# A change to a kernel

A Trainium2 kernel in Tile. Each change is traced through the code before it is run; then its result is given, and at the end why.

## The inputs

From the reference program:

~~~python
D_MODEL = 1024
BATCH = 1
SEQ = 256
DEPTH = 2
DN_HEADS = 8
DN_DK = 128
DN_DV = 128
DN_CONV = 4
DN_CHUNK = 64
SB_HEADS = 8
SB_DH = 64
SB_BLOCK = 128
D_FF = 3584
N_EXPERTS = 8
TOP_K = 2
MOE_BLOCK = 128
EPS = 1e-6
N_DENSE = (DEPTH + 1) // 2
N_MOE = DEPTH // 2
N_BRANCH = 2
DN_QK = DN_HEADS * DN_DK
DN_V = DN_HEADS * DN_DV
SB_W = SB_HEADS * SB_DH
_WIDTHS = (2 * DN_QK + DN_V, DN_V, DN_HEADS, DN_HEADS, SB_W, SB_W, SB_W, N_BRANCH * D_MODEL)
IN_COLS = sum(_WIDTHS)
SPLIT_AT = tuple(int(s) for s in np.cumsum(_WIDTHS)[:-1])
kernel_name = "hybrid_deltanet_stickbreaking_moe_adaln"
_drawn_inputs = setup_inputs
def setup_inputs(seed: int = 0) -> dict:
    key = jax.random.key(seed)
    ks = jax.random.split(key, 26)
    f32 = jnp.float32
    def nrm(k, shape, scale):
        return jax.random.normal(k, shape, f32) * scale
    L = DEPTH
    dt = jnp.exp(jax.random.uniform(ks[9], (L, DN_HEADS), f32, math.log(1e-3), math.log(1e-1)))
    return {
        "x": nrm(ks[0], (BATCH, SEQ, D_MODEL), 1.0),
        "c": nrm(ks[1], (BATCH, D_MODEL), 1.0),
        "ada_w": nrm(ks[2], (L, D_MODEL, 6 * D_MODEL), 0.5 * D_MODEL ** -0.5),
        "ada_b": nrm(ks[3], (L, 6 * D_MODEL), 0.02),
        "norm_mix": 1.0 + nrm(ks[4], (L, D_MODEL), 0.05),
        "norm_ffn": 1.0 + nrm(ks[5], (L, D_MODEL), 0.05),
        "w_in": nrm(ks[6], (L, D_MODEL, IN_COLS), D_MODEL ** -0.5),
        "conv_w": nrm(ks[7], (L, DN_CONV, 2 * DN_QK + DN_V), DN_CONV ** -0.5),
        "dn_a_log": jnp.log(jax.random.uniform(ks[8], (L, DN_HEADS), f32, 1.0, 16.0)),
        "dn_dt_bias": dt + jnp.log(-jnp.expm1(-dt)),
        "dn_out_norm": 1.0 + nrm(ks[10], (L, DN_DV), 0.05),
        "w_up_dn": nrm(ks[11], (L, DN_V, D_MODEL), DN_V ** -0.5),
        "w_up_sb": nrm(ks[12], (L, SB_W, D_MODEL), SB_W ** -0.5),
        "w_out": nrm(ks[13], (L, D_MODEL, D_MODEL), D_MODEL ** -0.5),
        "ffn_w1": nrm(ks[14], (N_DENSE, D_MODEL, D_FF), D_MODEL ** -0.5),
        "ffn_w3": nrm(ks[15], (N_DENSE, D_MODEL, D_FF), D_MODEL ** -0.5),
        "ffn_w2": nrm(ks[16], (N_DENSE, D_FF, D_MODEL), D_FF ** -0.5),
        "router_w": nrm(ks[17], (N_MOE, D_MODEL, N_EXPERTS), D_MODEL ** -0.5),
        "router_b": nrm(ks[18], (N_MOE, N_EXPERTS), 0.01),
        "moe_w1": nrm(ks[19], (N_MOE, N_EXPERTS, D_MODEL, D_FF), D_MODEL ** -0.5),
        "moe_w3": nrm(ks[20], (N_MOE, N_EXPERTS, D_MODEL, D_FF), D_MODEL ** -0.5),
        "moe_w2": nrm(ks[21], (N_MOE, N_EXPERTS, D_FF, D_MODEL), D_FF ** -0.5),
        "final_norm": 1.0 + nrm(ks[22], (D_MODEL,), 0.05),
    }
def setup_inputs(seed=0):
    import zlib
    import numpy as np
    out = dict(_drawn_inputs(seed))
    spreads = {}
    factors = {'norm_mix': 2.989, 'dn_out_norm': 5.083, 'router_b': 32.734, 'norm_ffn': 4.529}
    for name, (base, spread) in spreads.items():
        noise = np.random.default_rng([zlib.crc32(name.encode()), seed]).standard_normal(out[name].shape)
        drawn = base * np.exp(spread * noise) if base else spread * noise
        out[name] = __import__('jax').numpy.asarray(drawn.astype(out[name].dtype))
    for name, factor in factors.items():
        out[name] = (out[name] * factor).astype(out[name].dtype)
    return out
~~~

## The kernel

This version passes the check below. Parts that the changes do not touch are left out, as marked.

~~~python
from collections import deque
from contextlib import ExitStack, contextmanager
from itertools import chain
import numpy as np
import concourse.bass as bass
import concourse.tile as tile
from concourse import mybir
from concourse._compat import with_exitstack
F32 = mybir.dt.float32
F32R = mybir.dt.float32r
BF16 = mybir.dt.bfloat16
I32 = mybir.dt.int32
U32 = mybir.dt.uint32
AF = mybir.ActivationFunctionType
ALU = mybir.AluOpType
AX = mybir.AxisListType
P = 128
S = 256
D = 1024
KC = D // P
H = 8
HP = H // 2
CH = 64
NCH = S // CH
DEPTH = 2
DFF = 3584
NE = 8
SBH = 8
SBD = 64
EPS = 1e-6
NEG = -1e30
C_K, C_V, C_Z, C_BA, C_SQ, C_SK, C_SV, C_GD, C_GS = 1024, 2048, 3072, 4096, 4112, 4624, 5136, 5648, 6672
CST = {}
def constants():
    cols, at = [], 0
    def put(name, a):
        nonlocal at
        CST[name] = (at, at + a.shape[1])
        at += a.shape[1]
        cols.append(a.astype(np.float32))
# ... lines 41 to 54 left out
    tri = np.where(p < j, 0.0, NEG)
    put("mask", np.concatenate([tri, np.zeros((P, P)), tri], axis=1))
    return np.ascontiguousarray(np.concatenate(cols, axis=1))
_CST = constants()
@with_exitstack
def trunk_kernel(
    ctx: ExitStack,
    tc: tile.TileContext,
    x_in, c_in, ada_w, ada_b, norm_mix, norm_ffn, w_in, conv_w, dn_a_log, dn_dt_bias, dn_out_norm,
    w_up_dn, w_up_sb, w_out, ffn_w1, ffn_w3, ffn_w2, router_w, router_b, moe_w1, moe_w3, moe_w2,
    final_norm, cst_in, out, tap=lambda name, ap: None, stop=None,
):
    nc = tc.nc
    V, A, G, T = nc.vector, nc.scalar, nc.gpsimd, nc.tensor
    pc = ctx.enter_context(tc.tile_pool(name="pc", bufs=1))
    pw = ctx.enter_context(tc.tile_pool(name="pw", bufs=1))
    fixed = dict(raw=3, sm=28)
    phase_m = dict(hi=3, lo=3, r8=4, r4=2, f8=6, f4=6, t2=6, i2=5, s2=4, t2r=1)
    banks_m = dict(g=2, s=2, a=3, v=1)
    phase_f = dict(raw2=3, hi=6, lo=6, r8=2, f4=4, t2=4, t2r=4)
    phase_b = dict(raw2=2, hi=5, lo=5, r8=4, f8=1, f4=4, t2=5, t2r=4, xn=2, pe=4, pte=2)
    pools = dict(raw=pw, sm=pc)
    bufs = dict(fixed)
    uid = [0]
    def mk(tag, shape, dt=F32):
        uid[0] += 1
        import sys
        fr=sys._getframe(1)
        while fr.f_code.co_name in ('bank','sm'): fr=fr.f_back
        return pools[tag].tile(shape, dt, tag=tag, name=f"{tag}_{fr.f_code.co_name}{fr.f_lineno}_{uid[0]}", bufs=bufs[tag])
    @contextmanager
    def phase(name, tags, banks):
        with (
            tc.tile_pool(name=name, bufs=1) as pool,
            tc.tile_pool(name=name + "p", bufs=1, space=bass.MemoryType.PSUM) as pp,
        ):
            for t, n in tags.items():
                pools[t], bufs[t] = pool, n
            for t, n in banks.items():
                pools[t], bufs[t] = pp, n
            yield
        for t in tags:
            del pools[t]
    def bank(tag):
        return mk(tag, [P, 512])
    def sm(shape, dt=F32):
        n = int(np.prod(shape[1:]))
        t = mk("sm", [P, 16], dt)
        r = t[:, :n]
        if len(shape) == 3:
            r = r.rearrange("p (a b) -> p a b", b=shape[2])
        return r
    kept = CST["kept"][1]
    cst = pc.tile([P, kept], F32, tag="cst", name="cst")
    nc.scalar.dma_start(cst, cst_in[:, 0:kept])
    C = {k: cst[:, a:b] for k, (a, b) in CST.items() if b <= kept}
    ident = C["ident"]
    ones = pc.tile([P, P], F32, tag="ones", name="ones")
    G.memset(ones, 1.0)
    identb = pc.tile([P, P], BF16, tag="identb", name="identb")
    maskb = pc.tile([P, 3 * P], BF16, tag="maskb", name="maskb")
    A.copy(identb, ident)
    x = pc.tile([P, 2, D], F32, tag="x", name="x")
    nc.scalar.dma_start(x, x_in[0].rearrange("(b p) d -> p b d", p=P))
    cols = [pc.tile([P, 80], F32, tag=f"cols{l}", name=f"cols{l}") for l in range(DEPTH)]
    convc = [pc.tile([P, 4, 24], F32, tag=f"conv{l}", name=f"conv{l}") for l in range(DEPTH)]
    csil = pc.tile([P, KC], F32, tag="csil", name="csil")
    hrow = pc.tile([P, 2, 2 * H], F32, tag="hrow", name="hrow")
    def setup():
        mask = mk("t2", [P, 512])[:, : 3 * P]
        nc.scalar.dma_start(mask, cst_in[:, kept : kept + 3 * P])
        A.copy(maskb, mask)
        for l in range(DEPTH):
            rows = mk("t2", [P, 512])[:, :P]
            G.memset(rows, 0.0)
            nc.scalar.dma_start(rows[0:48, :], ada_b[l].rearrange("(r p) -> r p", p=P))
            nc.scalar.dma_start(rows[48:56, :], norm_mix[l].rearrange("(r p) -> r p", p=P))
            nc.scalar.dma_start(rows[56:64, :], norm_ffn[l].rearrange("(r p) -> r p", p=P))
            nc.scalar.dma_start(rows[64:65, :], dn_out_norm[l : l + 1, :])
            if l == 0:
                nc.scalar.dma_start(rows[65:73, :], c_in[0].rearrange("(r p) -> r p", p=P))
            rows2 = mk("t2", [P, 512])[:, :P]
            G.memset(rows2, 0.0)
            nc.scalar.dma_start(rows2[0:96, :], conv_w[l].rearrange("j (r p) -> (j r) p", p=P))
            ps = bank("a")
            T.transpose(ps[:, 0:P], rows, ident)
            T.transpose(ps[:, P : 2 * P], rows2, ident)
            V.tensor_copy(cols[l], ps[:, 0:80])
            V.tensor_copy(convc[l], ps[:, P : P + 96].rearrange("p (j r) -> p j r", r=24))
        A.activation(csil, cols[0][:, 65:73], AF.Silu)
        for l in range(DEPTH):
            nc.scalar.dma_start(hrow[:, l, 0:H], dn_dt_bias[l : l + 1, :].partition_broadcast(P))
            nc.scalar.dma_start(hrow[:, l, H : 2 * H], dn_a_log[l : l + 1, :].partition_broadcast(P))
    modc = [pc.tile([P, 48], F32, tag=f"mod{l}", name=f"mod{l}") for l in range(DEPTH)]
    def ada_unit(l, m, acc, q):
        raw = mk("raw", [P, 2048])
        rv = raw.rearrange("p (k n) -> p k n", n=D)
        nc.sync.dma_start(
            rv, ada_w[l, 256 * q : 256 * q + 256, m * D : (m + 1) * D].rearrange("(k p) n -> p k n", p=P)
        )
        for k in range(2):
            s = csil[:, 2 * q + k : 2 * q + k + 1]
            if q == 0 and k == 0:
                V.tensor_scalar(acc, rv[:, k, :], s, None, ALU.mult)
            else:
                V.scalar_tensor_tensor(acc, rv[:, k, :], s, acc, ALU.mult, ALU.add)
    def ada_end(l, m, acc):
        ps = bank("a")
        for j in range(KC):
            T.matmul(ps[:, j : j + 1], acc[:, j * P : (j + 1) * P], ones[:, 0:1], start=True, stop=True)
        V.tensor_add(modc[l][:, m * KC : (m + 1) * KC], ps[:, 0:KC], cols[l][:, m * KC : (m + 1) * KC])
    ada_todo = []
    def ada_queue(l, mods):
        for m in mods:
            acc = []
            for q in range(4):
                def unit(l=l, m=m, q=q, acc=acc):
                    if q == 0:
                        acc.append(mk("f4", [P, D]))
                    ada_unit(l, m, acc[0], q)
                    if q == 3:
                        ada_end(l, m, acc[0])
                ada_todo.append(unit)
    def ada_tick(n=1):
        for _ in range(n):
            if ada_todo:
                ada_todo.pop(0)()
    awc = [pc.tile([P, 2, KC], F32, tag=f"aw{l}", name=f"aw{l}") for l in range(DEPTH)]
    def rsqrt(v, shape):
        n = int(np.prod(shape[1:]))
        y, a, b = sm([P, n]), sm([P, n]), sm([P, n])
        V.tensor_scalar(y.bitcast(I32), v.bitcast(I32), -0.5, 1597463007.0, ALU.mult, ALU.add)
        for _ in range(3):
            V.tensor_mul(a, y, y)
            V.scalar_tensor_tensor(b, a, -0.5, v, ALU.mult, ALU.mult)
            V.scalar_tensor_tensor(y, b, 1.5, y, ALU.add, ALU.mult)
        return y
    turn = [0]
    def load(src, kc, n):
        turn[0] += 1
        raw = mk("raw2" if "raw2" in pools and turn[0] % 2 else "raw", [P, 2048])
        rv = raw[:, : kc * n].rearrange("p (k n) -> p k n", n=n)
        nc.sync.dma_start(rv, src)
        return rv
    def split(part, kc, n):
        hi = mk("hi", [P, 1024], F32R)
        lo = mk("lo", [P, 1024], F32R)
        hv = hi[:, : kc * n].rearrange("p (k n) -> p k n", n=n)
        lv = lo[:, : kc * n].rearrange("p (k n) -> p k n", n=n)
        A.copy(hv, part)
        V.tensor_sub(lv, part, hv.bitcast(F32))
        return hv, lv
    pieces = deque()
    def fill(n):
        for _ in range(n):
            while pieces and next(pieces[0], pieces) is pieces:
                pieces.popleft()
    def drain(gens):
        for g in gens:
            for _ in g:
                pass
    def until(g):
        while g in pieces:
            fill(1)
    def gemm_t(src, kc, n, act, each):
        xh, xl = act
        rv = load(src.rearrange("(k p) n -> p k n", p=P), kc, n)
        for b0 in range(n // 256):
            ps = bank("g")
            pv = ps.rearrange("p (b t) -> p b t", t=S)
            for b in range(2):
                cb = 2 * b0 + b
                hv, lv = split(rv[:, :, cb * P : (cb + 1) * P], kc, P)
                for k in range(kc):
                    T.matmul(pv[:, b, :], hv[:, k, :], xh[:, k, :], start=(k == 0), stop=False)
                    T.matmul(pv[:, b, :], hv[:, k, :], xl[:, k, :], start=False, stop=False)
                for k in range(kc):
                    T.matmul(pv[:, b, :], lv[:, k, :], xh[:, k, :], start=False, stop=(k == kc - 1))
                if b == 0:
                    yield
            each(b0, pv)
            yield
    def gemm_n(src, act, each):
        xh, xl = act
        rv = load(src.rearrange("(k p) n -> p k n", p=P), KC, 256)
        parts = [split(rv[:, 4 * q : 4 * q + 4, :], 4, 256) for q in range(2)]
        ps = bank("g")
        pv = ps.rearrange("p (b t) -> p b t", t=256)
        for b in range(2):
            w = slice(b * P, (b + 1) * P)
            for q, (hv, lv) in enumerate(parts):
                for i in range(4):
                    k = 4 * q + i
                    T.matmul(pv[:, b, :], xh[:, k, w], hv[:, i, :], start=(k == 0), stop=False)
                    T.matmul(pv[:, b, :], xl[:, k, w], hv[:, i, :], start=False, stop=False)
                for i in range(4):
                    k = 4 * q + i
                    T.matmul(pv[:, b, :], xh[:, k, w], lv[:, i, :], start=False, stop=(k == KC - 1))
            if b == 0:
                yield
        each(pv)
        yield
    def xnorm():
        ss = sm([P, 2])
        for b in range(2):
            junk = mk("f4", [P, D])
            A.activation(junk, x[:, b, :], AF.Square, accum_out=ss[:, b : b + 1])
        v = sm([P, 2])
        V.tensor_scalar(v, ss, 1.0 / D, EPS, ALU.mult, ALU.add)
        return rsqrt(v, [P, 2])
    def normed(l, first):
        m_sh, m_sc = (0, 1) if first else (3, 4)
        w0 = 48 if first else 56
        aw = awc[l][:, 0 if first else 1]
        V.scalar_tensor_tensor(
            aw, modc[l][:, m_sc * KC : (m_sc + 1) * KC], 1.0, cols[l][:, w0 : w0 + KC], ALU.add, ALU.mult
        )
        r = xnorm()
        hh = mk("r8", [P, KC, S], F32R)
        hl = mk("r8", [P, KC, S], F32R)
        xn = []
        for b in range(2):
            t = mk("f4", [P, D])
            V.tensor_scalar(t, x[:, b, :], r[:, b : b + 1], None, ALU.mult)
            xn.append(t)
        for g in range(KC // 2):
            ps = bank("a")
            pv = ps.rearrange("p (k t) -> p k t", t=S)
            for k in range(2):
                for b in range(2):
                    kc = 2 * g + k
                    T.transpose(pv[:, k, b * P : (b + 1) * P], xn[b][:, kc * P : (kc + 1) * P], ident)
            h32 = mk("t2", [P, 512]).rearrange("p (k t) -> p k t", t=S)
            for k in range(2):
                kc = 2 * g + k
                V.tensor_scalar(
                    h32[:, k, :], pv[:, k, :], aw[:, kc : kc + 1],
                    modc[l][:, m_sh * KC + kc : m_sh * KC + kc + 1], ALU.mult, ALU.add,
                )
            A.copy(hh[:, 2 * g : 2 * g + 2, :], h32)
            V.tensor_sub(hl[:, 2 * g : 2 * g + 2, :], h32, hh[:, 2 * g : 2 * g + 2, :].bitcast(F32))
        return (hh, hl), xn
    def gate_rows(l, m):
        gt = mk("f4", [P, D])
        for j in range(2):
            ps = bank("a")
            for i in range(4):
                kc = 4 * j + i
                dg = mk("t2", [P, 512])[:, :P]
                V.tensor_scalar(dg, ident, modc[l][:, m * KC + kc : m * KC + kc + 1], None, ALU.mult)
                T.matmul(ps[:, i * P : (i + 1) * P], ones, dg, start=True, stop=True)
            A.copy(gt[:, j * 512 : (j + 1) * 512], ps)
        return gt
    def mixer(l, act):
        wl = w_in[l]
        hh, hl = act
        bav = mk("t2", [P, 512])[:, : KC * 16].rearrange("p (k n) -> p k n", n=16)
        nc.scalar.dma_start(bav, wl[:, C_BA : C_BA + 16].rearrange("(k p) n -> p k n", p=P))
        bh, bl = (t.rearrange("p (k n) -> p k n", n=16) for t in mk("t2r", [P, 2, KC * 16], F32R).unbind(1)) \
            if False else [
                t[:, i].rearrange("p (k n) -> p k n", n=16)
                for t in [mk("t2r", [P, 2, KC * 16], F32R)] for i in range(2)
            ]
        A.copy(bh, bav)
        V.tensor_sub(bl, bav, bh.bitcast(F32))
        ps = bank("a")
        pba = ps[:, 0:32].rearrange("p (b n) -> p b n", n=16)
        for b in range(2):
            w = slice(b * P, (b + 1) * P)
            for k in range(KC):
                T.matmul(pba[:, b, :], hh[:, k, w], bh[:, k, :], start=(k == 0), stop=False)
                T.matmul(pba[:, b, :], hh[:, k, w], bl[:, k, :], start=False, stop=False)
                T.matmul(pba[:, b, :], hl[:, k, w], bh[:, k, :], start=False, stop=(k == KC - 1))
        bg = pc.tile([P, 2, 16], F32, tag="bg", name=f"bg{l}")
        e0, e1, e2 = sm([P, 2, H]), sm([P, 2, H]), sm([P, 2, H])
        A.activation(e0, pba[:, :, 0:H], AF.Exp, scale=-1.0)
        V.tensor_scalar(e0, e0, 1.0, None, ALU.add)
        V.reciprocal(bg[:, :, 0:H], e0)
        nega = sm([P, H])
        A.activation(nega, hrow[:, l, H : 2 * H], AF.Exp)
        V.tensor_tensor(e1, pba[:, :, H : 2 * H], hrow[:, l, 0:H].unsqueeze(1).broadcast_to([P, 2, H]), ALU.add)
        A.activation(e2, e1, AF.Abs)
        A.activation(e2, e2, AF.Exp, scale=-1.0)
        A.activation(e2, e2, AF.Ln, bias=1.0)
        V.scalar_tensor_tensor(e1, e1, 0.0, e2, ALU.max, ALU.add)
        V.scalar_tensor_tensor(
            bg[:, :, H : 2 * H], e1, -1.0, nega.unsqueeze(1).broadcast_to([P, 2, H]), ALU.mult, ALU.mult
        )
        hs = pc.tile([P, 6, HP, NCH], F32, tag="hs", name=f"hs{l}")
        pks = [bank("a")[:, 0:24].rearrange("p (k q n) -> p k q n", n=2, q=HP) for _ in range(2)]
        for n in range(NCH):
            pk = pks[n % 2]
            r = slice((n % 2) * CH, (n % 2) * CH + CH)
            for hp in range(2):
                o = slice(hp * CH, hp * CH + CH)
                bsl = bg[r, n // 2, hp : H : 2]
                gsl = bg[r, n // 2, H + hp : 2 * H : 2]
# ... lines 352 to 356 left out
        beta, gc, gl = hs[:, 0], hs[:, 1], hs[:, 2]
# ... lines 358 to 385 left out
        elast = pc.tile([P, NCH, H], F32, tag="elast", name=f"elast{l}")
# ... lines 387 to 389 left out
        A.activation(df, df, AF.Exp, scale=-1.0)
# ... lines 391 to 421 left out
        def natural(ct):
            ps = bank("v")
            pn = ps.rearrange("p (n d) -> p n d", d=P)
            for n in range(NCH):
                T.transpose(pn[:, n, :], ct[:, n].rearrange("p h c -> p (h c)"), ident)
            return pn
# ... lines 428 to 446 left out
        def on_q(p, pv):
            ct = qT[:, p]
            conv(pv, 2 * p, ct)
            rq = inv_norm(ct)
            V.tensor_scalar(rqs[:, p], rq, float(P**-0.5), None, ALU.mult)
        def on_v(p, pv):
            ct = mk("t2", [P, NCH, 2, CH])
            conv(pv, 16 + 2 * p, ct)
            pn = natural(ct)
            V.tensor_tensor(vb[:, p], pn, beta[:, p].unsqueeze(2).broadcast_to([P, NCH, P]), ALU.mult)
# ... lines 457 to 459 left out
        def proj(base, u, each):
            yield from gemm_t(wl[:, base + 256 * u : base + 256 * u + 256], KC, 256, act, lambda _, pv: each(u, pv))
        def z_unit(u):
            yield from proj(C_Z, u, lambda u, pv: A.activation(zs[:, 2 * u : 2 * u + 2, :], pv, AF.Silu))
            ada_tick()
# ... lines 465 to 471 left out
        def sk_unit(u):
            yield from proj(C_SK, u, lambda u, pv: A.copy(late["sqk"][:, 4 + 2 * u : 6 + 2 * u, :], pv))
        def sv_unit(u):
            yield from gemm_n(wl[:, C_SV + 256 * u : C_SV + 256 * u + 256], act,
                              lambda pv: A.copy(sv[:, :, 256 * u : 256 * u + 256], pv))
# ... lines 477 to 482 left out
        qk = mk("f4", [P, HP * NCH, CH])
        def inner(f, src, dec, dst):
            pv = bank("a").rearrange("p (i e) -> p i e", e=CH)
            for i in range(8):
# ... lines 487 to 586 left out
        def up_sb_unit(u):
            def each(b0, pv):
                ms = late["ms"][:, 4 * u + 2 * b0 : 4 * u + 2 * b0 + 2, :]
                V.scalar_tensor_tensor(ms, ms, 1.0, pv, ALU.add, ALU.mult)
            yield from gemm_t(w_up_sb[l][:, 512 * u : 512 * u + 512], 4, 512, (oh, ol), each)
            ada_tick()
# ... lines 593 to 604 left out
        for _ in range(6):
# ... lines 606 to 608 left out
        for _ in range(12):
# ... lines 610 to 683 left out
        for u in range(4):
            def on_dn(_, pv, u=u):
                w = slice(2 * u, 2 * u + 2)
                V.scalar_tensor_tensor(gd[:, w, :], gd[:, w, :], 1.0, pv, ALU.add, ALU.mult)
                V.tensor_add(ms[:, w, :], ms[:, w, :], gd[:, w, :])
                A.activation(mh[:, w, :], ms[:, w, :], AF.Copy, scale=0.5)
                V.scalar_tensor_tensor(
                    ml[:, w, :], ms[:, w, :], 0.5, mh[:, w, :].bitcast(F32), ALU.mult, ALU.subtract
                )
            drain([gemm_t(w_up_dn[l][:, 256 * u : 256 * u + 256], KC, 256, (th, tl), on_dn)])
            ada_tick()
        tap(f"mh{l}", mh.bitcast(F32))
        gt = gate_rows(l, 2)
        for u in range(4):
            def on_out(pv, u=u):
                w = slice(256 * u, 256 * u + 256)
                t = mk("t2", [P, 2, 256])
                V.tensor_tensor(t, pv, gt[:, w].unsqueeze(1).broadcast_to([P, 2, 256]), ALU.mult)
                V.tensor_add(x[:, :, w], x[:, :, w], t)
            drain([gemm_n(w_out[l][:, 256 * u : 256 * u + 256], (mh, ml), on_out)])
            ada_tick()
        tap(f"xm{l}", x)
    def ffn(l, j, act):
        acc = [[bank("a") for _ in range(2)] for _ in range(2)]
        NF = DFF // 256
        for f in range(NF):
            w = slice(256 * f, 256 * f + 256)
            sl = mk("t2", [P, 2, S])
            drain([gemm_t(ffn_w1[j][:, w], KC, 256, act, lambda _, pv: A.activation(sl, pv, AF.Silu))])
            gh = mk("t2r", [P, 512], F32R).rearrange("p (k t) -> p k t", t=S)
            gl = mk("t2r", [P, 512], F32R).rearrange("p (k t) -> p k t", t=S)
            def on3(_, pv):
                V.tensor_mul(sl, sl, pv)
                A.copy(gh, sl)
                V.tensor_sub(gl, sl, gh.bitcast(F32))
            drain([gemm_t(ffn_w3[j][:, w], KC, 256, act, on3)])
            rv = load(ffn_w2[j][w, :].rearrange("(k p) n -> p k n", p=P), 2, D)
            for k in range(2):
                hv, lv = split(rv[:, k : k + 1, :], 1, D)
                for b in range(2):
                    tw = slice(b * P, (b + 1) * P)
                    for nb in range(2):
                        nw = slice(512 * nb, 512 * nb + 512)
                        first, last = f == 0 and k == 0, f == NF - 1 and k == 1
                        T.matmul(acc[b][nb], gh[:, k, tw], hv[:, 0, nw], start=first, stop=False)
                        T.matmul(acc[b][nb], gh[:, k, tw], lv[:, 0, nw], start=False, stop=False)
                        T.matmul(acc[b][nb], gl[:, k, tw], hv[:, 0, nw], start=False, stop=last)
            ada_tick(2)
        gt = gate_rows(l, 5)
        for b in range(2):
            for nb in range(2):
                nw = slice(512 * nb, 512 * nb + 512)
                t = mk("t2", [P, 512])
                V.tensor_mul(t, acc[b][nb], gt[:, nw])
                V.tensor_add(x[:, b, nw], x[:, b, nw], t)
        tap(f"xf{l}", x)
    def route(j, act):
        hh, hl = act
        raw = mk("t2", [P, 512])
        rw = raw[:, : KC * NE].rearrange("p (k n) -> p k n", n=NE)
        nc.scalar.dma_start(rw, router_w[j].rearrange("(k p) n -> p k n", p=P))
        rb = pc.tile([P, NE], F32, tag="rb", name="rb")
        nc.scalar.dma_start(rb, router_b[j : j + 1, :].partition_broadcast(P))
        rh = mk("t2r", [P, 512], F32R)[:, : KC * NE].rearrange("p (k n) -> p k n", n=NE)
        rl = mk("t2r", [P, 512], F32R)[:, : KC * NE].rearrange("p (k n) -> p k n", n=NE)
        A.copy(rh, rw)
        V.tensor_sub(rl, rw, rh.bitcast(F32))
        ps = bank("a")
        pg = ps[:, 0 : 2 * NE].rearrange("p (b n) -> p b n", n=NE)
        for b in range(2):
            w = slice(b * P, (b + 1) * P)
            for k in range(KC):
                T.matmul(pg[:, b, :], hh[:, k, w], rh[:, k, :], start=(k == 0), stop=False)
                T.matmul(pg[:, b, :], hh[:, k, w], rl[:, k, :], start=False, stop=False)
                T.matmul(pg[:, b, :], hl[:, k, w], rh[:, k, :], start=False, stop=(k == KC - 1))
        rt = pc.tile([P, 6, 2, NE], F32, tag="rt", name="rt")
        lg, oa, wt, pos, tmp = (rt[:, i] for i in range(5))
        V.tensor_tensor(lg, pg, rb.unsqueeze(1).broadcast_to([P, 2, NE]), ALU.add)
        m8, i8 = sm([P, 2, NE]), sm([P, 2, NE], U32)
        for b in range(2):
            V.max(m8[:, b, :], lg[:, b, :])
            V.max_index(i8[:, b, :], m8[:, b, :], lg[:, b, :])
        top = sm([P, 2, 2])
        V.tensor_copy(top, i8[:, :, 0:2])
        wgt = sm([P, 2, 2])
        V.tensor_sub(wgt, m8[:, :, 0:2], m8[:, :, 0:1].broadcast_to([P, 2, 2]))
        A.activation(wgt, wgt, AF.Exp)
        den = sm([P, 2])
        V.tensor_reduce(den, wgt, AX.X, ALU.add)
        V.reciprocal(den, den)
        V.tensor_tensor(wgt, wgt, den.unsqueeze(2).broadcast_to([P, 2, 2]), ALU.mult)
        io = C["iota"][:, 0:NE]
        for b in range(2):
            V.tensor_scalar(oa[:, b, :], io, top[:, b, 0:1], None, ALU.is_equal)
            V.tensor_scalar(tmp[:, b, :], io, top[:, b, 1:2], None, ALU.is_equal)
            V.tensor_scalar(wt[:, b, :], oa[:, b, :], wgt[:, b, 0:1], None, ALU.mult)
            V.scalar_tensor_tensor(wt[:, b, :], tmp[:, b, :], wgt[:, b, 1:2], wt[:, b, :], ALU.mult, ALU.add)
        V.tensor_add(oa, oa, tmp)
        ps = bank("a")
        T.matmul(ps[:, 0:NE], C["before"], oa[:, 0, :], start=True, stop=True)
        T.matmul(ps[:, NE : 2 * NE], C["before"], oa[:, 1, :], start=True, stop=False)
        T.matmul(ps[:, NE : 2 * NE], ones, oa[:, 0, :], start=False, stop=True)
        V.tensor_copy(pos, ps[:, 0 : 2 * NE].rearrange("p (b n) -> p b n", n=NE))
        ps = bank("a")
        T.matmul(ps[:, 0:NE], ones, oa[:, 0, :], start=True, stop=False)
        T.matmul(ps[:, 0:NE], ones, oa[:, 1, :], start=False, stop=True)
        most = pc.tile([P, 1], F32, tag="most", name="most")
        mosti = pc.tile([P, 1], I32, tag="mosti", name="mosti")
        V.tensor_reduce(most, ps[:, 0:NE], AX.X, ALU.max)
        V.tensor_copy(mosti, most)
        return oa, wt, pos, mosti
    def experts(l, j, xnh, xnl, oa, wt, pos, fm, fresh):
        pes = {}
        def gather(e0):
# ... lines 798 to 807 left out
            for g in range(KC // 2):
                ps = bank("a")
                pv = ps.rearrange("p (k t) -> p k t", t=2 * P)
                for k in range(2):
                    kc = 2 * g + k
                    n = 0
                    for b in range(2):
                        for src in (xnh, xnl):
                            T.matmul(
                                pv[:, k, :], src[:, b, kc * P : (kc + 1) * P],
                                pe[:, b].rearrange("p e s -> p (e s)"),
                                start=(n == 0), stop=(n == 3),
                            )
                            n += 1
                h32 = mk("t2", [P, 512]).rearrange("p (k t) -> p k t", t=2 * P)
                for k in range(2):
                    kc = 2 * g + k
                    V.tensor_scalar(
                        h32[:, k, :], pv[:, k, :], awc[l][:, 1, kc : kc + 1],
                        modc[l][:, 3 * KC + kc : 3 * KC + kc + 1], ALU.mult, ALU.add,
                    )
                A.copy(gh[:, 2 * g : 2 * g + 2, :], h32)
                V.tensor_sub(gl[:, 2 * g : 2 * g + 2, :], h32, gh[:, 2 * g : 2 * g + 2, :].bitcast(F32))
            return gh, gl
        def halves(src, kc, n):
            rv = load(src.rearrange("(k p) n -> p k n", p=P), kc, n)
            for i in range(2):
                yield split(rv[:, i * kc // 2 : (i + 1) * kc // 2, :], kc // 2, n)
        def up(wsrc, xh, xl):
            ps = bank("g")
            for u in range(2):
                for i, (hv, lv) in enumerate(halves(wsrc[512 * u : 512 * u + 512, :], 4, 512)):
                    k0 = 4 * u + 2 * i
                    for k in range(2):
# ... lines 842 to 846 left out
        NF = DFF // 512
# ... lines 848 to 873 left out
        def turned(s1):
# ... lines 875 to 881 left out
            return gh, gl
        def down(e, f, gh, gl):
            ye = st[e][2]
            for u in range(2):
                r0 = 512 * f + 256 * u
                for i, (hv, lv) in enumerate(halves(moe_w2[j, e][r0 : r0 + 256, :], 2, D)):
                    kk = 2 * u + i
                    gs = slice(kk * P, (kk + 1) * P)
                    first, last = f == 0 and kk == 0, f == NF - 1 and kk == 3
                    for nb in range(2):
                        nw = slice(512 * nb, 512 * nb + 512)
                        T.matmul(ye[nb], gh[:, gs], hv[:, 0, nw], start=first, stop=False)
                        T.matmul(ye[nb], gl[:, gs], hv[:, 0, nw], start=False, stop=False)
                    for nb in range(2):
                        nw = slice(512 * nb, 512 * nb + 512)
                        T.matmul(ye[nb], gh[:, gs], lv[:, 0, nw], start=False, stop=last)
        def finish(e):
            pte, ws, ye = st.pop(e)
            yh = mk("f4", [P, D], F32R)
            yl = mk("f4", [P, D], F32R)
            for nb in range(2):
                nw = slice(512 * nb, 512 * nb + 512)
                A.activation(yh[:, nw], ye[nb], AF.Copy, scale=ws)
                V.scalar_tensor_tensor(yl[:, nw], ye[nb], ws, yh[:, nw].bitcast(F32), ALU.mult, ALU.subtract)
            for b in range(2):
                for nb in range(2):
                    nw = slice(512 * nb, 512 * nb + 512)
                    ps = bank("a")
                    T.matmul(ps, pte[:, b * P : (b + 1) * P], yh[:, nw], start=True, stop=False)
                    T.matmul(ps, pte[:, b * P : (b + 1) * P], yl[:, nw], start=False, stop=True)
                    if fresh and e == 0:
                        A.copy(fm[:, b, nw], ps)
                    else:
                        V.tensor_add(fm[:, b, nw], fm[:, b, nw], ps)
        gath = {0: gather(0)}
        late = None
        for e in range(NE):
            begin(e)
            for f in range(NF):
# ... lines 921 to 929 left out
                late = (e, f, s1)
                if e % 2 == 1 and f == 3 and e < NE - 1:
                    gath[(e + 1) // 2] = gather(e + 1)
        g = turned(late[2])
        down(late[0], late[1], *g)
        finish(late[0])
    def moe(l, j):
        act, xn = normed(l, False)
        xnh = mk("xn", [P, 2, D], F32R)
        xnl = mk("xn", [P, 2, D], F32R)
        for b in range(2):
            A.copy(xnh[:, b, :], xn[b])
            V.tensor_sub(xnl[:, b, :], xn[b], xnh[:, b, :].bitcast(F32))
        oa, wt, pos, most = route(j, act)
        fm = mk("f8", [P, 2, D])
        experts(l, j, xnh, xnl, oa, wt, pos, fm, True)
        many = nc.values_load(most[0:1, 0:1], min_val=0, max_val=S)
        with tc.If(many > P):
            V.tensor_scalar(pos, pos, float(-P), None, ALU.add)
            experts(l, j, xnh, xnl, oa, wt, pos, fm, False)
        gt = gate_rows(l, 5)
        for b in range(2):
            t = mk("f4", [P, D])
            V.tensor_mul(t, fm[:, b, :], gt)
            V.tensor_add(x[:, b, :], x[:, b, :], t)
    with phase("m0", phase_m, banks_m):
        setup()
        ada_queue(0, [0, 1])
        ada_tick(99)
        ada_queue(0, [2, 3, 4, 5])
        act, _ = normed(0, True)
        tap("h0", act[0].bitcast(F32))
        mixer(0, act)
        ada_tick(99)
    with phase("f0", phase_f, dict(g=3, a=5)):
        ada_queue(1, range(6))
        ffn(0, 0, normed(0, False)[0])
        ada_tick(99)
    if stop == "l0":
        nc.sync.dma_start(out[0].rearrange("(b p) d -> p b d", p=P), x)
        return
    with phase("m1", phase_m, banks_m):
        mixer(1, normed(1, True)[0])
    with phase("e1", phase_b, dict(g=2, a=6)):
        moe(1, 0)
        fn = mk("f4", [P, D])
        nc.scalar.dma_start(fn, final_norm.unsqueeze(0).partition_broadcast(P))
        r = xnorm()
        for b in range(2):
            V.scalar_tensor_tensor(x[:, b, :], x[:, b, :], r[:, b : b + 1], fn, ALU.mult, ALU.mult)
            nc.sync.dma_start(out[0].rearrange("(b p) d -> p b d", p=P)[:, b, :], x[:, b, :])
_INS = [
    "x", "c", "ada_w", "ada_b", "norm_mix", "norm_ffn", "w_in", "conv_w", "dn_a_log", "dn_dt_bias", "dn_out_norm",
    "w_up_dn", "w_up_sb", "w_out", "ffn_w1", "ffn_w3", "ffn_w2", "router_w", "router_b", "moe_w1", "moe_w3",
    "moe_w2", "final_norm",
]
_OUTS = [((1, S, D), "float32")]
def kernel(**inputs):
    import concourse.bacc as _bacc
    from concourse.bass_utils import run_bass_kernel_spmd as _run
    nc = _bacc.Bacc("TRN2", target_bir_lowering=False, num_devices=1)
    arrays, args = {}, []
    for name in _INS:
        a = np.ascontiguousarray(inputs[name])
        arrays[f"in_{name}_dram"] = a
        args.append(nc.dram_tensor(f"in_{name}_dram", a.shape, mybir.dt.from_np(a.dtype), kind="ExternalInput").ap())
    arrays["in_cst_dram"] = _CST
    args.append(nc.dram_tensor("in_cst_dram", _CST.shape, F32, kind="ExternalInput").ap())
    for i, (shape, dtype) in enumerate(_OUTS):
        dt = mybir.dt.from_np(np.dtype(dtype))
        args.append(nc.dram_tensor(f"out_{i}_dram", shape, dt, kind="ExternalOutput").ap())
    with tile.TileContext(nc) as tc:
        trunk_kernel(tc, *args)
    r = _run(nc, [arrays], core_ids=[0])
    return r.results[0]["out_0_dram"]
~~~

## The check

Each version is built for the chip and then run in the instruction-level simulator with its race detector on. The run must end, and the outputs must be finite and agree with the reference within bounds. A version can fail by a data race, a semaphore race, a deadlock, NaN or inf, wrong values, a read of memory that it has not written, or a refusal by the build. The simulator fills memory that was never written with NaN and refuses most reads of bytes that still belong to an earlier tile. Tile gives a tile its slot at its first write; tiles of one tag take their slots in the order in which the code first writes them, while other ready work may be reordered; a deadlock over slots is found when the kernel is built.

## Change 1, to the kernel above

~~~diff
--- before.py
+++ after.py
@@ -69,7 +69,7 @@
     pc = ctx.enter_context(tc.tile_pool(name="pc", bufs=1))
     pw = ctx.enter_context(tc.tile_pool(name="pw", bufs=1))
     fixed = dict(raw=3, sm=28)
-    phase_m = dict(hi=3, lo=3, r8=4, r4=2, f8=6, f4=6, t2=6, i2=5, s2=4, t2r=1)
+    phase_m = dict(hi=3, lo=3, r8=4, r4=2, f8=6, f4=6, t2=6, i2=5, s2=4)
     banks_m = dict(g=2, s=2, a=3, v=1)
     phase_f = dict(raw2=3, hi=6, lo=6, r8=2, f4=4, t2=4, t2r=4)
     phase_b = dict(raw2=2, hi=5, lo=5, r8=4, f8=1, f4=4, t2=5, t2r=4, xn=2, pe=4, pte=2)
@@ -104,6 +104,9 @@
         if len(shape) == 3:
             r = r.rearrange("p (a b) -> p a b", b=shape[2])
         return r
+    csil = pc.tile([P, KC], F32, tag="csil", name="csil")
+    nc.scalar.dma_start(csil, c_in[0].rearrange("(k p) -> p k", p=P))
+    A.activation(csil, csil, AF.Silu)
     kept = CST["kept"][1]
     cst = pc.tile([P, kept], F32, tag="cst", name="cst")
     nc.scalar.dma_start(cst, cst_in[:, 0:kept])
@@ -118,33 +121,28 @@
     nc.scalar.dma_start(x, x_in[0].rearrange("(b p) d -> p b d", p=P))
     cols = [pc.tile([P, 80], F32, tag=f"cols{l}", name=f"cols{l}") for l in range(DEPTH)]
     convc = [pc.tile([P, 4, 24], F32, tag=f"conv{l}", name=f"conv{l}") for l in range(DEPTH)]
-    csil = pc.tile([P, KC], F32, tag="csil", name="csil")
     hrow = pc.tile([P, 2, 2 * H], F32, tag="hrow", name="hrow")
-    def setup():
-        mask = mk("t2", [P, 512])[:, : 3 * P]
-        nc.scalar.dma_start(mask, cst_in[:, kept : kept + 3 * P])
-        A.copy(maskb, mask)
-        for l in range(DEPTH):
-            rows = mk("t2", [P, 512])[:, :P]
-            G.memset(rows, 0.0)
-            nc.scalar.dma_start(rows[0:48, :], ada_b[l].rearrange("(r p) -> r p", p=P))
-            nc.scalar.dma_start(rows[48:56, :], norm_mix[l].rearrange("(r p) -> r p", p=P))
-            nc.scalar.dma_start(rows[56:64, :], norm_ffn[l].rearrange("(r p) -> r p", p=P))
-            nc.scalar.dma_start(rows[64:65, :], dn_out_norm[l : l + 1, :])
-            if l == 0:
-                nc.scalar.dma_start(rows[65:73, :], c_in[0].rearrange("(r p) -> r p", p=P))
-            rows2 = mk("t2", [P, 512])[:, :P]
-            G.memset(rows2, 0.0)
-            nc.scalar.dma_start(rows2[0:96, :], conv_w[l].rearrange("j (r p) -> (j r) p", p=P))
-            ps = bank("a")
-            T.transpose(ps[:, 0:P], rows, ident)
-            T.transpose(ps[:, P : 2 * P], rows2, ident)
-            V.tensor_copy(cols[l], ps[:, 0:80])
-            V.tensor_copy(convc[l], ps[:, P : P + 96].rearrange("p (j r) -> p j r", r=24))
-        A.activation(csil, cols[0][:, 65:73], AF.Silu)
-        for l in range(DEPTH):
-            nc.scalar.dma_start(hrow[:, l, 0:H], dn_dt_bias[l : l + 1, :].partition_broadcast(P))
-            nc.scalar.dma_start(hrow[:, l, H : 2 * H], dn_a_log[l : l + 1, :].partition_broadcast(P))
+    def setup(l):
+        if l == 0:
+            mask = mk("t2", [P, 512])[:, : 3 * P]
+            nc.scalar.dma_start(mask, cst_in[:, kept : kept + 3 * P])
+            A.copy(maskb, mask)
+        rows = mk("t2", [P, 512])[:, :P]
+        G.memset(rows, 0.0)
+        nc.scalar.dma_start(rows[0:48, :], ada_b[l].rearrange("(r p) -> r p", p=P))
+        nc.scalar.dma_start(rows[48:56, :], norm_mix[l].rearrange("(r p) -> r p", p=P))
+        nc.scalar.dma_start(rows[56:64, :], norm_ffn[l].rearrange("(r p) -> r p", p=P))
+        nc.scalar.dma_start(rows[64:65, :], dn_out_norm[l : l + 1, :])
+        rows2 = mk("t2", [P, 512])[:, :P]
+        G.memset(rows2, 0.0)
+        nc.scalar.dma_start(rows2[0:96, :], conv_w[l].rearrange("j (r p) -> (j r) p", p=P))
+        ps = bank("a")
+        T.transpose(ps[:, 0:P], rows, ident)
+        T.transpose(ps[:, P : 2 * P], rows2, ident)
+        V.tensor_copy(cols[l], ps[:, 0:80])
+        V.tensor_copy(convc[l], ps[:, P : P + 96].rearrange("p (j r) -> p j r", r=24))
+        nc.scalar.dma_start(hrow[:, l, 0:H], dn_dt_bias[l : l + 1, :].partition_broadcast(P))
+        nc.scalar.dma_start(hrow[:, l, H : 2 * H], dn_a_log[l : l + 1, :].partition_broadcast(P))
     modc = [pc.tile([P, 48], F32, tag=f"mod{l}", name=f"mod{l}") for l in range(DEPTH)]
     def ada_unit(l, m, acc, q):
         raw = mk("raw", [P, 2048])
@@ -227,6 +225,7 @@
                 hv, lv = split(rv[:, :, cb * P : (cb + 1) * P], kc, P)
                 for k in range(kc):
                     T.matmul(pv[:, b, :], hv[:, k, :], xh[:, k, :], start=(k == 0), stop=False)
+                for k in range(kc):
                     T.matmul(pv[:, b, :], hv[:, k, :], xl[:, k, :], start=False, stop=False)
                 for k in range(kc):
                     T.matmul(pv[:, b, :], lv[:, k, :], xh[:, k, :], start=False, stop=(k == kc - 1))
@@ -254,29 +253,32 @@
                 yield
         each(pv)
         yield
-    def xnorm():
-        ss = sm([P, 2])
+    ssp = pc.tile([P, 2, 4], F32, tag="ssp", name="ssp")
+    def sumsq(b, w, part):
+        junk = mk("t2", [P, 512])[:, : w.stop - w.start]
+        A.activation(junk, x[:, b, w], AF.Square, accum_out=ssp[:, b, part : part + 1])
+    def inv_rms(parts):
+        v = sm([P, 2])
+        V.tensor_reduce(v, ssp[:, :, 0:parts], AX.X, ALU.add)
+        V.tensor_scalar(v, v, 1.0 / D, EPS, ALU.mult, ALU.add)
+        return rsqrt(v, [P, 2])
+    def unit_rows(parts):
+        r = inv_rms(parts)
+        xn = []
         for b in range(2):
-            junk = mk("f4", [P, D])
-            A.activation(junk, x[:, b, :], AF.Square, accum_out=ss[:, b : b + 1])
-        v = sm([P, 2])
-        V.tensor_scalar(v, ss, 1.0 / D, EPS, ALU.mult, ALU.add)
-        return rsqrt(v, [P, 2])
-    def normed(l, first):
+            t = mk("f4", [P, D])
+            V.tensor_scalar(t, x[:, b, :], r[:, b : b + 1], None, ALU.mult)
+            xn.append(t)
+        return xn
+    def normed(l, first, xn):
         m_sh, m_sc = (0, 1) if first else (3, 4)
         w0 = 48 if first else 56
         aw = awc[l][:, 0 if first else 1]
         V.scalar_tensor_tensor(
             aw, modc[l][:, m_sc * KC : (m_sc + 1) * KC], 1.0, cols[l][:, w0 : w0 + KC], ALU.add, ALU.mult
         )
-        r = xnorm()
         hh = mk("r8", [P, KC, S], F32R)
         hl = mk("r8", [P, KC, S], F32R)
-        xn = []
-        for b in range(2):
-            t = mk("f4", [P, D])
-            V.tensor_scalar(t, x[:, b, :], r[:, b : b + 1], None, ALU.mult)
-            xn.append(t)
         for g in range(KC // 2):
             ps = bank("a")
             pv = ps.rearrange("p (k t) -> p k t", t=S)
@@ -285,15 +287,35 @@
                     kc = 2 * g + k
                     T.transpose(pv[:, k, b * P : (b + 1) * P], xn[b][:, kc * P : (kc + 1) * P], ident)
             h32 = mk("t2", [P, 512]).rearrange("p (k t) -> p k t", t=S)
-            for k in range(2):
-                kc = 2 * g + k
-                V.tensor_scalar(
-                    h32[:, k, :], pv[:, k, :], aw[:, kc : kc + 1],
-                    modc[l][:, m_sh * KC + kc : m_sh * KC + kc + 1], ALU.mult, ALU.add,
-                )
-            A.copy(hh[:, 2 * g : 2 * g + 2, :], h32)
-            V.tensor_sub(hl[:, 2 * g : 2 * g + 2, :], h32, hh[:, 2 * g : 2 * g + 2, :].bitcast(F32))
-        return (hh, hl), xn
+            affine(hh[:, 2 * g : 2 * g + 2, :], hl[:, 2 * g : 2 * g + 2, :], h32, pv, l, 0 if first else 1, m_sh, 2 * g)
+        return hh, hl
+    def affine(hi, lo, h32, pv, l, i, m_sh, kc0):
+        for k in range(2):
+            aw = awc[l][:, i, kc0 + k : kc0 + k + 1]
+            sh = modc[l][:, m_sh * KC + kc0 + k : m_sh * KC + kc0 + k + 1]
+            A.activation(hi[:, k, :], pv[:, k, :], AF.Identity, bias=sh, scale=aw)
+            V.tensor_scalar(h32[:, k, :], pv[:, k, :], aw, sh, ALU.mult, ALU.add)
+        V.tensor_sub(lo, h32, hi.bitcast(F32))
+    def narrow_weights(src, n):
+        raw = mk("t2", [P, 512])[:, : KC * n].rearrange("p (k n) -> p k n", n=n)
+        nc.scalar.dma_start(raw, src.rearrange("(k p) n -> p k n", p=P))
+        w = mk("hi", [P, 1024], F32R)
+        G.memset(w.bitcast(F32), 0.0)
+        wv = w.rearrange("p (k n) -> p k n", n=P)
+        A.copy(wv[:, :, 0:n], raw)
+        V.tensor_sub(wv[:, :, n : 2 * n], raw, wv[:, :, 0:n].bitcast(F32))
+        return wv
+    def narrow(wv, n, act):
+        ps = bank("a")
+        for i, part in enumerate(act):
+            for k in range(KC):
+                T.matmul(ps[:, 0:S], wv[:, k, :], part[:, k, :], start=(i == 0 and k == 0), stop=(i == 1 and k == KC - 1))
+        t = mk("t2", [P, 512])
+        A.copy(t[0 : 2 * n, 0:S], ps[0 : 2 * n, 0:S])
+        ps = bank("a")
+        for b in range(2):
+            T.transpose(ps[:, 2 * n * b : 2 * n * (b + 1)], t[0 : 2 * n, b * P : (b + 1) * P], ident[0 : 2 * n, 0 : 2 * n])
+        return ps[:, 0 : 4 * n].rearrange("p (b h n) -> p b n h", b=2, h=2)
     def gate_rows(l, m):
         gt = mk("f4", [P, D])
         for j in range(2):
@@ -305,34 +327,18 @@
                 T.matmul(ps[:, i * P : (i + 1) * P], ones, dg, start=True, stop=True)
             A.copy(gt[:, j * 512 : (j + 1) * 512], ps)
         return gt
-    def mixer(l, act):
+    def mixer(l, act, wba):
         wl = w_in[l]
-        hh, hl = act
-        bav = mk("t2", [P, 512])[:, : KC * 16].rearrange("p (k n) -> p k n", n=16)
-        nc.scalar.dma_start(bav, wl[:, C_BA : C_BA + 16].rearrange("(k p) n -> p k n", p=P))
-        bh, bl = (t.rearrange("p (k n) -> p k n", n=16) for t in mk("t2r", [P, 2, KC * 16], F32R).unbind(1)) \
-            if False else [
-                t[:, i].rearrange("p (k n) -> p k n", n=16)
-                for t in [mk("t2r", [P, 2, KC * 16], F32R)] for i in range(2)
-            ]
-        A.copy(bh, bav)
-        V.tensor_sub(bl, bav, bh.bitcast(F32))
-        ps = bank("a")
-        pba = ps[:, 0:32].rearrange("p (b n) -> p b n", n=16)
-        for b in range(2):
-            w = slice(b * P, (b + 1) * P)
-            for k in range(KC):
-                T.matmul(pba[:, b, :], hh[:, k, w], bh[:, k, :], start=(k == 0), stop=False)
-                T.matmul(pba[:, b, :], hh[:, k, w], bl[:, k, :], start=False, stop=False)
-                T.matmul(pba[:, b, :], hl[:, k, w], bh[:, k, :], start=False, stop=(k == KC - 1))
+        ba = pc.tile([P, 2, 16], F32, tag="ba", name=f"ba{l}")
+        V.tensor_reduce(ba, narrow(wba, 16, act), AX.X, ALU.add)
         bg = pc.tile([P, 2, 16], F32, tag="bg", name=f"bg{l}")
         e0, e1, e2 = sm([P, 2, H]), sm([P, 2, H]), sm([P, 2, H])
-        A.activation(e0, pba[:, :, 0:H], AF.Exp, scale=-1.0)
+        A.activation(e0, ba[:, :, 0:H], AF.Exp, scale=-1.0)
         V.tensor_scalar(e0, e0, 1.0, None, ALU.add)
         V.reciprocal(bg[:, :, 0:H], e0)
         nega = sm([P, H])
         A.activation(nega, hrow[:, l, H : 2 * H], AF.Exp)
-        V.tensor_tensor(e1, pba[:, :, H : 2 * H], hrow[:, l, 0:H].unsqueeze(1).broadcast_to([P, 2, H]), ALU.add)
+        V.tensor_tensor(e1, ba[:, :, H : 2 * H], hrow[:, l, 0:H].unsqueeze(1).broadcast_to([P, 2, H]), ALU.add)
         A.activation(e2, e1, AF.Abs)
         A.activation(e2, e2, AF.Exp, scale=-1.0)
         A.activation(e2, e2, AF.Ln, bias=1.0)
@@ -700,10 +706,13 @@
                 t = mk("t2", [P, 2, 256])
                 V.tensor_tensor(t, pv, gt[:, w].unsqueeze(1).broadcast_to([P, 2, 256]), ALU.mult)
                 V.tensor_add(x[:, :, w], x[:, :, w], t)
+                for b in range(2):
+                    sumsq(b, w, u)
             drain([gemm_n(w_out[l][:, 256 * u : 256 * u + 256], (mh, ml), on_out)])
             ada_tick()
         tap(f"xm{l}", x)
     def ffn(l, j, act):
+        gt = gate_rows(l, 5)
         acc = [[bank("a") for _ in range(2)] for _ in range(2)]
         NF = DFF // 256
         for f in range(NF):
@@ -729,36 +738,21 @@
                         T.matmul(acc[b][nb], gh[:, k, tw], lv[:, 0, nw], start=False, stop=False)
                         T.matmul(acc[b][nb], gl[:, k, tw], hv[:, 0, nw], start=False, stop=last)
             ada_tick(2)
-        gt = gate_rows(l, 5)
         for b in range(2):
             for nb in range(2):
                 nw = slice(512 * nb, 512 * nb + 512)
                 t = mk("t2", [P, 512])
                 V.tensor_mul(t, acc[b][nb], gt[:, nw])
                 V.tensor_add(x[:, b, nw], x[:, b, nw], t)
+                sumsq(b, nw, nb)
         tap(f"xf{l}", x)
-    def route(j, act):
-        hh, hl = act
-        raw = mk("t2", [P, 512])
-        rw = raw[:, : KC * NE].rearrange("p (k n) -> p k n", n=NE)
-        nc.scalar.dma_start(rw, router_w[j].rearrange("(k p) n -> p k n", p=P))
+    def route(j, act, wr):
         rb = pc.tile([P, NE], F32, tag="rb", name="rb")
         nc.scalar.dma_start(rb, router_b[j : j + 1, :].partition_broadcast(P))
-        rh = mk("t2r", [P, 512], F32R)[:, : KC * NE].rearrange("p (k n) -> p k n", n=NE)
-        rl = mk("t2r", [P, 512], F32R)[:, : KC * NE].rearrange("p (k n) -> p k n", n=NE)
-        A.copy(rh, rw)
-        V.tensor_sub(rl, rw, rh.bitcast(F32))
-        ps = bank("a")
-        pg = ps[:, 0 : 2 * NE].rearrange("p (b n) -> p b n", n=NE)
-        for b in range(2):
-            w = slice(b * P, (b + 1) * P)
-            for k in range(KC):
-                T.matmul(pg[:, b, :], hh[:, k, w], rh[:, k, :], start=(k == 0), stop=False)
-                T.matmul(pg[:, b, :], hh[:, k, w], rl[:, k, :], start=False, stop=False)
-                T.matmul(pg[:, b, :], hl[:, k, w], rh[:, k, :], start=False, stop=(k == KC - 1))
         rt = pc.tile([P, 6, 2, NE], F32, tag="rt", name="rt")
         lg, oa, wt, pos, tmp = (rt[:, i] for i in range(5))
-        V.tensor_tensor(lg, pg, rb.unsqueeze(1).broadcast_to([P, 2, NE]), ALU.add)
+        V.tensor_reduce(lg, narrow(wr, NE, act), AX.X, ALU.add)
+        V.tensor_tensor(lg, lg, rb.unsqueeze(1).broadcast_to([P, 2, NE]), ALU.add)
         m8, i8 = sm([P, 2, NE]), sm([P, 2, NE], U32)
         for b in range(2):
             V.max(m8[:, b, :], lg[:, b, :])
@@ -820,14 +814,7 @@
                             )
                             n += 1
                 h32 = mk("t2", [P, 512]).rearrange("p (k t) -> p k t", t=2 * P)
-                for k in range(2):
-                    kc = 2 * g + k
-                    V.tensor_scalar(
-                        h32[:, k, :], pv[:, k, :], awc[l][:, 1, kc : kc + 1],
-                        modc[l][:, 3 * KC + kc : 3 * KC + kc + 1], ALU.mult, ALU.add,
-                    )
-                A.copy(gh[:, 2 * g : 2 * g + 2, :], h32)
-                V.tensor_sub(gl[:, 2 * g : 2 * g + 2, :], h32, gh[:, 2 * g : 2 * g + 2, :].bitcast(F32))
+                affine(gh[:, 2 * g : 2 * g + 2, :], gl[:, 2 * g : 2 * g + 2, :], h32, pv, l, 1, 3, 2 * g)
             return gh, gl
         def halves(src, kc, n):
             rv = load(src.rearrange("(k p) n -> p k n", p=P), kc, n)
@@ -934,13 +921,15 @@
         down(late[0], late[1], *g)
         finish(late[0])
     def moe(l, j):
-        act, xn = normed(l, False)
+        wr = narrow_weights(router_w[j], NE)
+        xn = unit_rows(4)
+        act = normed(l, False, xn)
         xnh = mk("xn", [P, 2, D], F32R)
         xnl = mk("xn", [P, 2, D], F32R)
         for b in range(2):
             A.copy(xnh[:, b, :], xn[b])
             V.tensor_sub(xnl[:, b, :], xn[b], xnh[:, b, :].bitcast(F32))
-        oa, wt, pos, most = route(j, act)
+        oa, wt, pos, most = route(j, act, wr)
         fm = mk("f8", [P, 2, D])
         experts(l, j, xnh, xnl, oa, wt, pos, fm, True)
         many = nc.values_load(most[0:1, 0:1], min_val=0, max_val=S)
@@ -950,31 +939,41 @@
         gt = gate_rows(l, 5)
         for b in range(2):
             t = mk("f4", [P, D])
-            V.tensor_mul(t, fm[:, b, :], gt)
-            V.tensor_add(x[:, b, :], x[:, b, :], t)
+            for h in range(2):
+                w = slice(512 * h, 512 * h + 512)
+                V.tensor_mul(t[:, w], fm[:, b, w], gt[:, w])
+                V.tensor_add(x[:, b, w], x[:, b, w], t[:, w])
+                sumsq(b, w, h)
     with phase("m0", phase_m, banks_m):
-        setup()
-        ada_queue(0, [0, 1])
+        for b in range(2):
+            for h in range(2):
+                sumsq(b, slice(512 * h, 512 * h + 512), h)
+        xn = unit_rows(2)
+        setup(0)
+        ada_queue(0, [1, 0])
         ada_tick(99)
+        wba = narrow_weights(w_in[0][:, C_BA : C_BA + 16], 16)
+        act = normed(0, True, xn)
+        tap("h0", act[0].bitcast(F32))
+        setup(1)
         ada_queue(0, [2, 3, 4, 5])
-        act, _ = normed(0, True)
-        tap("h0", act[0].bitcast(F32))
-        mixer(0, act)
+        mixer(0, act, wba)
         ada_tick(99)
     with phase("f0", phase_f, dict(g=3, a=5)):
         ada_queue(1, range(6))
-        ffn(0, 0, normed(0, False)[0])
+        ffn(0, 0, normed(0, False, unit_rows(4)))
         ada_tick(99)
     if stop == "l0":
         nc.sync.dma_start(out[0].rearrange("(b p) d -> p b d", p=P), x)
         return
     with phase("m1", phase_m, banks_m):
-        mixer(1, normed(1, True)[0])
+        wba = narrow_weights(w_in[1][:, C_BA : C_BA + 16], 16)
+        mixer(1, normed(1, True, unit_rows(2)), wba)
     with phase("e1", phase_b, dict(g=2, a=6)):
         moe(1, 0)
         fn = mk("f4", [P, D])
         nc.scalar.dma_start(fn, final_norm.unsqueeze(0).partition_broadcast(P))
-        r = xnorm()
+        r = inv_rms(2)
         for b in range(2):
             V.scalar_tensor_tensor(x[:, b, :], x[:, b, :], r[:, b : b + 1], fn, ALU.mult, ALU.mult)
             nc.sync.dma_start(out[0].rearrange("(b p) d -> p b d", p=P)[:, b, :], x[:, b, :])
@@ -998,7 +997,7 @@
     for i, (shape, dtype) in enumerate(_OUTS):
         dt = mybir.dt.from_np(np.dtype(dtype))
         args.append(nc.dram_tensor(f"out_{i}_dram", shape, dt, kind="ExternalOutput").ap())
-    with tile.TileContext(nc) as tc:
+    with tile.TileContext(nc, schedule_with_timeline_sim=True) as tc:
         trunk_kernel(tc, *args)
     r = _run(nc, [arrays], core_ids=[0])
     return r.results[0]["out_0_dram"]
~~~

### Trace

1. Hunks in order.
- `phase_m` loses tag `t2r`.
- `csil` is loaded straight from `c_in` and goes through Silu in place.
- `setup` becomes `setup(l)`; rows 65:73 are no longer filled.
- `gemm_t` splits its hi/lo loop.
- `xnorm` becomes `sumsq` (tag `t2`, new tile `ssp` [P,2,4]), `inv_rms` and `unit_rows`.
- `affine` replaces three instruction groups in `normed` and `gather`.
- `narrow_weights` (tags `t2`, `hi`) and `narrow` (two `a` banks, one `t2`) replace the small matmuls in `mixer` and `route`; `ba` is new.
- `ffn` forms `gt` early.
- `moe` works in halves and adds `sumsq`.
- The phase bodies are reordered.
- `TileContext` gets `schedule_with_timeline_sim=True`.

2. Removed `t2r`. The printed `mixer` used it once, for `bh, bl`, and that use is gone. `ffn` asks for it under `phase_f`, which keeps it. Parts of `mixer` are left out, so a further use there cannot be judged.

3. `csil`. Element (p,k) comes from `c[128k+p]`. The former path transposed row 65+k, column p, giving the same value. `ada_unit` reads `csil[:, 2q+k]` for weight row 256q+128k+p, which matches. The source steps 128 elements in its last dim, so it takes one descriptor per element: 1024 over 16 engines, far below the 65,535 that the Trainium skill's DMA page gives per engine. It calls such a pattern slow, not illegal. Whether the builder objects is not shown.

4. `setup(l)`. Column ranges of `cols[l]` in use are 0:48, 48:64 and 64. Columns 65:80 come from the memset rows, so the copy `ps[:, 0:80]` reads written data. `setup(0)` precedes `ada_queue(0, [1, 0])`, whose `ada_end` reads `cols[0]`. `setup(1)` writes `cols[1]`, `convc[1]` and `hrow[:, 1]` before `mixer(0)`; layer 1 first needs `cols[1]` in `f0` and the other two in `m1`. `hrow[:, 0]` is written by `setup(0)`. The `maskb` write stays in the first call.

5. `gemm_t` order. For k=0, `start=True` is the first matmul into `pv[:, b, :]`; then k=1..7 with `xh`, 0..7 with `xl`, 0..7 with `lv`, the last stopping. Does b=1's start clear b=0's bits in that bank? It does, but b=0 has finished accumulating by then, so its data stands. This closes on the loop nesting.

6. `ssp` coverage, followed through the whole program.
- In `m0`, `sumsq(b, 512h.., h)` writes parts 0,1 for b=0,1, and `unit_rows(2)` reads 0:2.
- `mixer` writes parts u=0..3 with w=256u.., each after its `V.tensor_add(x[:, :, w], ...)`; `unit_rows(4)` follows in `f0` and in `moe`.
- `ffn` writes parts nb=0,1; `unit_rows(2)` follows in `m1`.
- `moe` writes h=0,1; `inv_rms(2)` follows.

Does `accum_out` add onto an old value when a part is reused? The removed `xnorm` pointed it at an unwritten `ss`, and a read of that would have failed the check; the output is therefore a fresh sum. Stale parts 2,3 are outside `0:2`. The reduce takes [P,2,parts] to [P,2], as `v` has.

7. `affine`. For k=0 and 1, ScalarE writes `hi` from `pv` with `[P,1]` bias and scale; VectorE writes `h32` from the same PSUM half. Do the two readers collide in the bank? The Trainium skill's PSUM page says even read against read on one bank and quadrant collides. Both operands belong to one tracked PSUM tile, and Tile orders same-bank accesses of two engines, so the pair is serialized. Numerically, ACTIVATE does one fused rounding while VectorE may round twice; `lo = h32 - hi` absorbs that difference, so hi+lo still represents `h32`. The gather call passes i=1, m_sh=3, as the deleted lines had. `awc[l][:, i]` is written at the head of `normed` before either use.

8. `narrow_weights`, n=16: raw is 8x16=128 columns of `t2`. `w` is 1024 columns, all zeroed by GpSimd in SBUF, then columns 0:16 of each k hold hi and 16:32 hold the residue. For n=8 they are 0:8 and 8:16. All 128 stationary columns are written before the matmul. The zeros are written through an F32 view and then read as F32R; zero is exact in either. Whether a builder rule requires every byte to come from an F32R writer is not stated by the Trainium skill.

9. `narrow`, n=16. Stationary [128,128], moving [128,256], output `ps[:, 0:256]` at 1 KiB of a 2 KiB bank. First i=0,k=0 starts, i=1,k=7 stops: 16 matmuls. Output row j<16 is hi·(hh+hl), row 16+j is lo·(hh+hl). The copy moves partitions 0:32 to `t[0:32, 0:256]`. Transposes take [32,128] to `ps[:, 0:32]` and `ps[:, 32:64]` with a 32x32 identity. The view `p (b h n) -> p b n h` maps column 32b+16h+n, matching the layout, and reducing h gives [P,2,16]. For n=8 the input is 16 rows and columns are 16b+8h+n. VectorE has one PSUM input. The second transpose's bit clear leaves the first's data.

10. Could slots lock? In `m0`, `xn` holds two of six `f4`; one ada accumulator at a time takes a third. `wba` holds one of three `hi` until `narrow`, the first work in `mixer`; `normed` and `setup(1)` take no `hi`. `narrow` takes two of three `a` banks in turn, and the first is free after the ScalarE copy. In `e1`, `wr` holds one of five `hi`, and `route` consumes it before any expert load. These waits all point backwards in code order.

11. Early `gt` in `ffn`. It reads `modc[0]` chunk 5, complete after the closing `ada_tick(99)` of `m0`. Two `a` banks are used and freed before `acc` takes four of five, leaving one for `ada_end`. `f4`=4: `xn` two, done by the end of `normed`, then `gt` one throughout plus one ada accumulator. At the tail, `t` and the `sumsq` junk use `t2`=4, each short-lived.

12. Layer-0 mods. Order [1,0] still fills chunks 0 and 1 before `normed(0, True, xn)`. The queue [2,3,4,5] is made before `mixer`, and `normed` never ticks, so chunk 2 is reached by the same ticks as before.

13. `ba` and `ssp` add at most a few hundred bytes per partition while `t2r` gives 1 KiB back. The `ba` slot of layer 0 has its readers finished long before `ba1`. In `moe`, the halves cover columns 0:1024, and `sumsq` reads x after each add, outside the `If`.

14. The scheduler option may change how ready work is reordered, but dependencies remain tracked; its effect beyond that is not shown. The riskiest new access is the packed read in `narrow`, closed by `rearrange("p (b h n) -> p b n h", b=2, h=2)` agreeing with the transposes. No fault follows from the printed lines. The remaining risk is a build objection to the strided `csil` load or to the F32 memset under an F32R matmul. The forecast is a pass.

Verdict before the run: it passes the check (chance of passing: 77 in 100).

### Result

The version passed the check.

## Why change 1 passed

A near version read memory that it had not written, or went out of bounds:

~~~text
RuntimeError: Attempt to read data for sbuf tensor cols0_73 (id: 12) accessed memory that's uninitialized
~~~

From that version to this one:

~~~diff
--- before.py
+++ after.py
@@ -950,7 +950,7 @@
                 sumsq(b, slice(512 * h, 512 * h + 512), h)
         xn = unit_rows(2)
+        setup(0)
         ada_queue(0, [1, 0])
         ada_tick(99)
-        setup(0)
         wba = narrow_weights(w_in[0][:, C_BA : C_BA + 16], 16)
         act = normed(0, True, xn)
~~~

The easiest break is the order of `setup(0)` and the modulation units. `ada_end` runs `V.tensor_add(modc[l][:, m * KC : (m + 1) * KC], ps[:, 0:KC], cols[l][:, m * KC : (m + 1) * KC])`. `cols[0]` has one writer, `V.tensor_copy(cols[l], ps[:, 0:80])` in `setup`. The change moves `csil` out of `setup`, so `ada_unit` no longer depends on it; `ada_end` still does. The passing version writes `setup(0)` above `ada_queue(0, [1, 0])` and `ada_tick(99)`, so the add has an earlier writer to depend on.

The near version traces `setup(0)` after `ada_tick(99)`. At the add no write of `cols[0]` has been traced, and the later copy can only be ordered behind the read. The message names `cols0_73` as uninitialized. The reader is likely the `ada_end` add for m=1, columns 8:16, the first unit group in the queue; the message does not name the instruction. The rule comes from the message and the stated check: a VectorE read such as this add's needs a write already made. Tile's dependencies, for their part, follow the order in which the code traces accesses. Before change 1, the whole `setup()` stood ahead of the queue, which protected the same add.

On a chip. No chip run of this version is shown, and a pass in the simulator leaves that open.

The trace in hindsight. Step 4 decided it: it names `ada_end` as the reader of `cols[0]` and puts `setup(0)` ahead of it. Step 14 calls the packed read in `narrow` the riskiest, while the near run failed at `cols0`; that is a ranking, and step 4 had closed the real place. The pass settles, for build and simulator, the doubts about the strided `csil` load, the F32 `memset` under an F32R matmul, the slots, and `t2r` in the left-out mixer lines, since no phase before `m0` puts `t2r` in `pools`, so such a use would fail at `pools[tag]`. Step 4's list of used `cols` columns and step 12's "same ticks as before" rest partly on left-out lines.

To carry over. When a setup routine is split or moved so that other work can start earlier, list each persistent tile it writes and check that its write is traced above the first read, including reads inside queued closures at the point where they are run.
